# A change to a kernel

A Trainium2 kernel in raw Bass. Each change is traced through the code before it is run; then its result is given, and at the end why.

## The inputs

From the reference program:

~~~python
D_MODEL = 1024
BATCH = 1
SEQ = 1024
DEPTH = 2
N_MIXERS = 2
HEAD_DIM = 64
ROPE_THETA = 500000.0
ROT_DIM = HEAD_DIM // 4
DIL_GROUPS = ((128, 1), (512, 4), (2048, 16))
DIL_HEADS = 4
N_DIL_HEADS = len(DIL_GROUPS) * DIL_HEADS
DIL_WIDTH = N_DIL_HEADS * HEAD_DIM
WIN_BLOCK = 64
MEM_LEN = 256
MEM_HEADS = 4
MEM_WIDTH = MEM_HEADS * HEAD_DIM
MLA_HEADS = 8
MLA_NOPE = 64
MLA_ROPE = 32
MLA_V = 64
Q_LORA = 256
KV_LORA = 128
MLA_Q_BLOCK = 128
N_GROUPS = 4
EXPERTS_PER_GROUP = 8
N_EXPERTS = N_GROUPS * EXPERTS_PER_GROUP
TOP_K = 2
D_EXPERT = 512
MOE_BLOCK = 128
LN_EPS = 1e-5
RMS_EPS = 1e-6
NEG_INF = -1e30
ALPHA = (2 * DEPTH) ** 0.25
BETA = (8 * DEPTH) ** -0.25
N_A_LAYERS = (DEPTH + 1) // 2
N_B_LAYERS = DEPTH // 2
A_IN_WIDTH = 3 * DIL_WIDTH + MEM_WIDTH
B_IN_WIDTH = Q_LORA + KV_LORA + MLA_ROPE + MEM_WIDTH
A_OUT_IN = DIL_HEADS * HEAD_DIM + MEM_WIDTH
B_OUT_IN = MLA_HEADS * MLA_V + MEM_WIDTH
kernel_name = "hybrid_dilated_mla_hmoe_encoder"
def setup_inputs(seed: int = 0) -> dict:
    key = jax.random.key(seed)
    ks = iter(jax.random.split(key, 32))
    def nrm(shape, scale):
        return jax.random.normal(next(ks), shape, jnp.float32) * scale
    D = D_MODEL
    return {
        "x": nrm((BATCH, SEQ, D), 1.0),
        "mem": nrm((BATCH, MEM_LEN, D), 1.0),
        "a_w_in": nrm((N_A_LAYERS, D, A_IN_WIDTH), D ** -0.5),
        "a_w_out": nrm((N_A_LAYERS, A_OUT_IN, D), A_OUT_IN ** -0.5 * BETA),
        "b_w_in": nrm((N_B_LAYERS, D, B_IN_WIDTH), D ** -0.5),
        "b_q_norm": 1.0 + nrm((N_B_LAYERS, Q_LORA), 0.02),
        "b_w_qb": nrm((N_B_LAYERS, Q_LORA, MLA_HEADS * (MLA_NOPE + MLA_ROPE)), Q_LORA ** -0.5),
        "b_kv_norm": 1.0 + nrm((N_B_LAYERS, KV_LORA), 0.02),
        "b_w_kvb": nrm((N_B_LAYERS, KV_LORA, MLA_HEADS * (MLA_NOPE + MLA_V)), KV_LORA ** -0.5),
        "b_w_out": nrm((N_B_LAYERS, B_OUT_IN, D), B_OUT_IN ** -0.5 * BETA),
        "mem_w_kv": nrm((DEPTH, D, 2 * MEM_WIDTH), D ** -0.5),
        "ln_mix_g": 1.0 + nrm((DEPTH, D), 0.02),
        "ln_mix_b": nrm((DEPTH, D), 0.02),
        "ln_ffn_g": 1.0 + nrm((DEPTH, D), 0.02),
        "ln_ffn_b": nrm((DEPTH, D), 0.02),
        "router_w_grp": nrm((DEPTH, D, N_GROUPS), D ** -0.5),
        "router_b_grp": nrm((DEPTH, N_GROUPS), 0.01),
        "router_w_exp": nrm((DEPTH, D, N_EXPERTS), D ** -0.5),
        "router_b_exp": nrm((DEPTH, N_EXPERTS), 0.01),
        "exp_w_gate": nrm((DEPTH, N_EXPERTS, D, D_EXPERT), D ** -0.5),
        "exp_w_up": nrm((DEPTH, N_EXPERTS, D, D_EXPERT), D ** -0.5),
        "exp_w_down": nrm((DEPTH, N_EXPERTS, D_EXPERT, D), D_EXPERT ** -0.5 * BETA),
    }
def setup_inputs(seed=0):
    import zlib
    import numpy as np
    out = dict(_drawn_inputs(seed))
    spreads = {}
    factors = {'b_q_norm': 8.0, 'b_kv_norm': 8.0, 'router_b_grp': 7.754, 'router_b_exp': 7.27}
    for name, (base, spread) in spreads.items():
        noise = np.random.default_rng([zlib.crc32(name.encode()), seed]).standard_normal(out[name].shape)
        drawn = base * np.exp(spread * noise) if base else spread * noise
        out[name] = __import__('jax').numpy.asarray(drawn.astype(out[name].dtype))
    for name, factor in factors.items():
        out[name] = (out[name] * factor).astype(out[name].dtype)
    return out
~~~

## The kernel

This version passes the check below. Parts that the changes do not touch are left out, as marked.

~~~python
import numpy as np
from contextlib import ExitStack
import concourse.bass as bass
from concourse import mybir
F32 = mybir.dt.float32
I32 = mybir.dt.int32
ALU = mybir.AluOpType
ACT = mybir.ActivationFunctionType
AX = mybir.AxisListType
P = 128
D = 1024
S = 1024
DEPTH = 2
KT = D // P
TT = S // P
HALF = 512
DH = 64
DIL_GROUPS = ((128, 1), (512, 4), (2048, 16))
NG = len(DIL_GROUPS)
GH = 4
GW = GH * DH
PADW = S + 2 * DH
MEM = 256
# ... lines 24 to 38 left out
WIDE, NARROW = 64, 32
CAP = WIDE + NARROW
# ... lines 41 to 45 left out
VW = GH * DV
OSTR = VW + GH
PART = 4096
def build(nc, io):
    with ExitStack() as ctx:
        def sb(name, shape, dt=F32):
            return ctx.enter_context(nc.sbuf_tensor(name, shape, dt))
        def sem(name):
            return ctx.enter_context(nc.semaphore(name))
# ... lines 55 to 57 left out
        km_t = sb("mem_keys_t", [P, 2, MEM])
        v_mem = sb("mem_values", [P, 2, VW])
        ln_gb = sb("ln_gb", [P, 2, D])
# ... lines 61 to 69 left out
        mean_var = sb("ln_mean_var", [P, TT, 2])
        std = sb("ln_std", [P, TT])
        rstd = sb("ln_rstd", [P, TT, 2])
# ... lines 73 to 87 left out
        ps = ctx.enter_context(nc.psum_tensor("banks", [P, 8, HALF], F32))
# ... lines 89 to 97 left out
        def by_head(v):
            return v.rearrange("p a (h c) -> p a h c", c=DV)
        def ring_at(kb, *shape):
            return at(kb, *shape, base=ring)
        X = at(0, TT, D)
# ... lines 103 to 116 left out
        mem_w = [at(0, KT, 2 * GW), ring_at(48, KT, 2 * GW)]
        mem_t = [at(16, KT, MEM), ring_at(64, KT, MEM)]
# ... lines 119 to 136 left out
        xs = at(32, 2, D)
        xs_t = [at(40, KT, CAP), at(44, KT, CAP)]
# ... lines 139 to 141 left out
        ys = at(56, 2, D)
# ... lines 143 to 147 left out
        slot_d = [nc.dram_tensor(f"overflow_rows_{l}", [SLOTS + CAP, 2], I32).ap() for l in range(DEPTH)]
        y_d = [nc.dram_tensor(f"expert_out_{l}", [2 * S, D], F32).ap() for l in range(DEPTH)]
        consts_in = sem("consts_in")
        infos_in = sem("infos_in")
        zeroed = sem("zeroed")
# ... lines 153 to 158 stand in the diff
        mem_kv_dve = sem("mem_kv_dve")
        x_in = [sem("x_in0"), sem("x_in1")]
        x_rest_in = [sem("x_rest_in0"), sem("x_rest_in1")]
        w_in = [sem("w_in0"), sem("w_in1")]
# ... lines 163 to 204 left out
        rs_step = sem("rstd_step")
        rs_done = sem("rstd_done")
        norm_done = sem("norm_done")
# ... lines 208 to 213 stand in the diff
        xt_dve = sem("xt_dve")
        r_ps = sem("router_ps")
        r_out = sem("router_out")
# ... lines 217 to 239 left out
        y_act = sem("y_act")
        y_dve = sem("y_dve")
        ys_out = [sem("ys_out0"), sem("ys_out1")]
# ... lines 243 to 258 left out
        lat_scaled = sem("lat_scaled")
        lat_ps = sem("lat_ps")
        lat_t = sem("lat_t")
        head_act = sem("head_act")
# ... lines 263 to 269 stand in the diff
            eng.sem_inc(fenced, 1)
        LAYER_UNITS = [NG * TT + TT, MLA_H * TT + TT]
        unit0 = {(0, g): g * TT for g in range(NG)}
# ... lines 273 to 288 left out
        def pipeline(eng, step, begun=False, before_last=None):
# ... lines 290 to 294 left out
            with eng.Fori(1, (TT - 2) // 2) as i:
# ... lines 296 to 299 left out
                before_last()
            step((0, TT), False, False, True)
        def straight(step, begun=False):
# ... lines 303 to 310 stand in the diff
        def plus(v, k):
            return (v[0], v[1] + k)
        def idx(v):
            return 2 * v[0] + v[1]
        def early(v, n):
            return isinstance(v[0], int) and idx(v) < n
# ... lines 317 to 320 left out
        def kv_of(layer, g):
            return (km_t, v_mem, qm_t) if g == "mem" else (k_t, v_a, q_t)
# ... lines 323 to 376 left out
        before = at(52, TT + 1, NE)
        hot_ids = at(48, 2, TT, 2, NE)
        hot_slot = at(56, 2, TT, CAP)
        @block.sync
# ... lines 381 to 388 stand in the diff
                if g == 1:
                    sp.wait_ge(mem_proj, 1)
                if g == 2:
                    sp.wait_ge(dve_full, 8)
                    sp.wait_ge(act_full, 13)
                w = io["a_w_in"][0].rearrange("(k p) n -> p k n", p=P)
                def weights(j):
                    return sp.dma_start(w_a[b][:, j], w[:, :, j * NG * GW + g * GW:j * NG * GW + (g + 1) * GW])
                src = io["x_t"][g].rearrange("(k p) n -> p k n", p=P)
                first = DH + HALF
                weights(0).then_inc(w_in[b], 16)
# ... lines 400 to 403 left out
                if g == 0:
                    sp.wait_ge(mem_proj, 1)
                    sp.dma_start(w_qm_a, w[:, :, 3 * NG * GW:]).then_inc(wqm_in, 16)
            def rope_loads(g):
                if g > 0:
                    sp.wait_ge(probs_t, g * TT)
                sp.dma_start(rope_a, io["rope_a"][g].rearrange("c p n -> p c n")).then_inc(rope_in, 16)
            def mask_load(m, b, units=0):
                if units > 0:
                    sp.wait_ge(masked, units)
                sp.dma_start(masked_by[:, b], io["masks"][m]).then_inc(mask_in[b], 16)
# ... lines 415 to 433 left out
            sp.dma_start(ident[:], io["ident"]).then_inc(consts_in, 16)
            sp.dma_start(tri[:], io["tri"]).then_inc(consts_in, 16)
            sp.dma_start(infos[:], io["infos"]).then_inc(infos_in, 16)
            mask_load(0, 0)
            mask_load(1, 1)
            for l in range(DEPTH):
                sp.dma_start(slot_d[l], io["nowhere"]).then_inc(slots_cleared, 16)
# ... lines 441 to 461 left out
            sp.dma_start(X, io["x"].rearrange("(t p) d -> p t d", p=P)).then_inc(x_res_in, 16)
            sp.dma_start(w_out[0], io["a_w_out"][0].rearrange("(k p) n -> p k n", p=P)).then_inc(wout_in, 16)
            def gb_loads(i, names, l):
                if i > 0:
                    sp.wait_ge(x_ready, i * (TT - 1))
                    sp.wait_ge(x_last, i)
                for c, n in enumerate(names):
                    sp.dma_start(ln_gb[:, c], io[n][l:l + 1].to_broadcast([P, D])).then_inc(gb_in, 16)
            def router_loads(l):
# ... lines 471 to 473 left out
                sp.dma_start(w_router[:, :, 0:N_GRP], io["router_w_grp"][l].rearrange("(k p) n -> p k n", p=P)).then_inc(router_in, 16)
# ... lines 475 to 485 left out
            def expert_phase(l):
# ... lines 487 to 518 left out
                if l == 1:
                    sp.wait_ge(ov[0]["xs"], 16)
                sp.dma_start(over_idx[0:CAP], slot_d[l][0:CAP]).then_inc(o["idx"], 16)
# ... lines 522 to 529 left out
                with sp.If(n_over > 0):
                    with sp.Fori(0, n_over) as j:
                        e = sp.value_load(over_i[0:1, bass.ds(j, 1)], min_val=0, max_val=NE - 1)
                        sp.wait_ge(gu_ps, NE * (l + 1) - (l == 1))
                        for m in range(2):
                            sp.dma_start(part_rows(OVER_SLOTS[l][m]), part_src(l, m, e)).then_inc(o["w_in"], 16)
                        sp.wait_ge(down_ps, NE * (l + 1) - (l == 1))
                        sp.dma_start(part_rows(OVER_SLOTS[l][2]), part_src(l, 2, e)).then_inc(o["w_in"], 16)
                        sp.wait_ge(o["out"], 16 * j + 16)
                        sp.dma_start(over_idx[0:CAP], slot_d[l][bass.ds(j * CAP + CAP, CAP)]).then_inc(o["idx"], 16)
# ... lines 540 to 542 left out
                for b in range(2):
                    sp.wait_ge(ys_out[b], 256 * (l + 1))
# ... lines 545 to 556 left out
            sp.dma_start(w_v, io["b_w_kvb"][0].rearrange("p (h c) -> p h c", c=2 * DH)[:, :, DH:]).then_inc(b_in, 16)
            sp.dma_start(rope_b[DH:QKB], io["rope_b"].rearrange("c p n -> p c n")).then_inc(b_in, 16)
            sp.dma_start(rms_g[:], io["b_norms"]).then_inc(b_in, 16)
            def head_weights(h, hb, first):
# ... lines 561 to 563 left out
                sp.dma_start(w_q_head[:, hb], io["b_w_qb"][0].rearrange("(k p) n -> p k n", p=P)[:, :, bass.ds(h * QKB, QKB)]).then_inc(hw_in[hb], 16)
                sp.dma_start(w_k_head[:, hb], io["b_w_kvb"][0][:, bass.ds(h * 2 * DH, DH)]).then_inc(hw_in[hb], 16)
# ... lines 566 to 570 left out
            sp.dma_start(w_out[1], io["b_w_out"][0].rearrange("(k p) n -> p k n", p=P)).then_inc(wout_in, 16)
# ... lines 572 to 576 left out
            for t in range(TT):
                wait_tokens(sp, 3, t)
                sp.dma_start(io["out"][t * P:(t + 1) * P], X[:, t]).then_inc(out_stored, 16)
            sp.wait_ge(out_stored, 16 * TT)
        @block.gpsimd
        def _(pool):
# ... lines 583 to 586 left out
            for v in (v_a, v_mem[:]):
                last = nc.gpsimd.memset(by_head(v)[:, :, :, DH:], 1.0)
# ... lines 589 to 599 left out
            def norm_scale(i, store_to=None):
                pool.wait_ge(gb_in, 32 * (i + 1))
                for t in range(TT):
                    n = i * (TT - 1) + t + 1
# ... lines 604 to 611 stand in the diff
            def experts(l):
                pool.wait_ge(r_ps, TT * (l + 1))
                nc.gpsimd.memset(xs[:], 0.0).then_inc(zeroed, 1)
# ... lines 615 to 621 left out
                def gather(e, n, b, first=False):
# ... lines 623 to 625 left out
                    nc.gpsimd.tensor_copy(g_idx[0:CAP, b:b + 1], idx_all[0:CAP, 0, bass.ds(e, 1)]).then_inc(idx_set, 1)
                    pool.wait_ge(idx_set, gathers_copy(e))
                    fence(pool)
                    pool.indirect_dma_start(xs[0:CAP, b], None, x1_d[l][:, :],
                                            bass.IndirectOffsetOnAxis(ap=g_idx[0:CAP, b:b + 1], axis=0),
                                            bounds_check=S - 1, oob_is_err=False).then_inc(xs_in[b], 16)
                def scatter(e, n, b, first=False):
                    if not first:
                        pool.wait_ge(ys_out[b], 16 * n)
                    nc.gpsimd.tensor_copy(s_idx[0:CAP, b:b + 1], idx_all[0:CAP, 1, bass.ds(e, 1)]).then_inc(idx_set, 1)
                    pool.wait_ge(idx_set, scatters_copy(e))
                    pool.wait_ge(y_act, 2 * n + b + 1)
                    pool.wait_ge(y_dve, 2 * n + b + 1)
                    fence(pool)
                    pool.indirect_dma_start(y_d[l][:, :], bass.IndirectOffsetOnAxis(ap=s_idx[0:CAP, b:b + 1], axis=0),
                                            ys[0:CAP, b], None, bounds_check=2 * S - 1, oob_is_err=False).then_inc(ys_out[b], 16)
# ... lines 642 to 657 left out
                for t in range(TT):
                    for k in range(2):
                        pool.indirect_dma_start(slot_d[l][:, :], bass.IndirectOffsetOnAxis(ap=slots_i[:, t, k:k + 1], axis=0),
                                                infos[:, t, k, :], None, bounds_check=SLOTS - 1, oob_is_err=False).then_inc(o["slots"], 16)
                scatter(NE - 4, n0 + NE // 2 - 2, 0)
                def over_gather(n):
                    pool.wait_ge(o["idx"], 16 * n + 16)
                    fence(pool)
                    pool.indirect_dma_start(xs[0:CAP, 0], None, x1_d[l][:, :],
                                            bass.IndirectOffsetOnAxis(ap=over_idx[0:CAP, 0:1], axis=0),
                                            bounds_check=S - 1, oob_is_err=False).then_inc(o["xs"], 16)
# ... lines 669 to 671 left out
                    scatter(e, n0 + e // 2, e % 2)
                pool.wait_ge(o["xs"], 16)
                n_over = pool.value_load(over_i[0:1, NOVER:NOVER + 1], min_val=0, max_val=NOVER)
# ... lines 675 to 680 stand in the diff
                        over_gather(j + 1)
                        pool.wait_ge(o["xs"], 16 * j + 32)
                        fence(pool)
# ... lines 684 to 693 left out
            norm_scale(3)
        @block.tensor
        def _(pe):
# ... lines 697 to 706 stand in the diff
                        last = mm(ps[:, 7, j * GW:(j + 1) * GW], mem_t[l][:, k, j * P:(j + 1) * P], mem_w[l][:, k, GW:], k == 0, k == KT - 1)
                last.then_inc(mem_proj, 1)
            na, nd = [0], [0]
            def for_act(cols, products):
                n = na[0]
                if n >= 2:
                    pe.wait_ge(act_free, n - 1)
                for k, (l_, r_) in enumerate(products):
                    last = mm(ps[:, 4 + n % 2, 0:cols], l_, r_, k == 0, k == len(products) - 1)
                last.then_inc(act_full, 1)
                na[0] += 1
            def for_dve(products):
# ... lines 719 to 721 left out
                for k, (l_, r_) in enumerate(products):
                    last = mm(ps[:, n % 4, :], l_, r_, k == 0, k == KT - 1)
                last.then_inc(dve_full, 1)
                nd[0] += 1
            def group_projection(g):
                b = g % 2
                uses = g // 2 + 1
                pe.wait_ge(w_in[b], 16 * uses)
# ... lines 730 to 732 left out
                for n, (j, h) in enumerate(QK_ORDER):
                    if n == 2:
                        pe.wait_ge(x_rest_in[b], 32 * uses)
# ... lines 736 to 741 stand in the diff
                    c0 = t * P + (0 if g == 0 else DH)
                    for_act(GW, [(x_t[b][:, k, c0:c0 + P], w_a[b][:, 2, k]) for k in range(KT)])
                if g == 0:
                    pe.wait_ge(wqm_in, 16)
                    for j in range(2):
                        for h in range(2):
                            if j == 1 and h == 1:
                                attention_step(0, g)((0, -1), True, False, False)
                            c0 = DH + h * HALF
                            for_act(HALF, [(w_qm_a[:, k, j * P:(j + 1) * P], x_t[b][:, k, c0:c0 + HALF]) for k in range(KT)])
            def attention_step(layer, g):
                keys, vals, queries = kv_of(layer, g)
                u0 = unit0[(layer, g)]
                def step(v, ahead, now, behind):
                    if ahead:
# ... lines 757 to 764 left out
                        if u0 > 0 or not early(w, 2):
                            pe.wait_ge(probs, u0 + idx(w) - 1)
# ... lines 767 to 799 left out
            def group_attention(layer, g):
# ... lines 801 to 804 left out
                else:
                    pe.wait_ge(mem_kv_act, layer + 1)
                    pe.wait_ge(mem_kv_dve, layer + 1)
# ... lines 808 to 907 left out
            def experts(l):
# ... lines 909 to 927 left out
                def down_of(e, n, b):
                    pe.wait_ge(ht_out, n0 + e + 1)
                    if not (isinstance(e, int) and n0 + e == 0):
                        pe.wait_ge(y_act, n0 + e)
# ... lines 932 to 953 left out
                pe.wait_ge(y_act, n0 + NE)
# ... lines 955 to 957 left out
                with pe.If(n_over > 0):
                    with pe.Fori(0, n_over) as j:
                        pe.wait_ge(o["xs"], 16 * j + 16)
                        row_transposes(0).then_inc(o["pe_steps"], 1)
                        pe.wait_ge(o["w_in"], 48 * j + 48)
                        pe.wait_ge(o["dve_steps"], 4 * j + 1)
                        gate_up([part_view(OVER_SLOTS[l][m]) for m in range(2)], xs_t[0]).then_inc(o["pe_steps"], 1)
                        pe.wait_ge(o["dve_steps"], 4 * j + 2)
                        hidden_transposes().then_inc(o["pe_steps"], 1)
# ... lines 967 to 972 stand in the diff
                pe.nop()
            def expert_sums():
                pe.wait_ge(diag_done, 1)
                for t in range(TT):
# ... lines 977 to 979 left out
                    for h in range(2):
                        for k in range(2):
                            last = mm(ps[:, 2 * (t % 4) + h], gate_diag[:, t, k], y_all[:, t, k, h * HALF:(h + 1) * HALF], k == 0, k == 1)
                    last.then_inc(sum_ps, 1)
            def token_latents(t):
# ... lines 985 to 988 left out
                for_act(LAT, [(XT[:, k, t * P:(t + 1) * P], w_in_b[:, k, 0:LAT]) for k in range(KT)])
# ... lines 990 to 1005 left out
            def head_projection(h, j):
# ... lines 1007 to 1017 left out
                elif j == 2:
                    for half in range(2):
                        mm(ps[half * DH:(half + 1) * DH, 7, :], w_k_head[:, hb],
                           ckv_t[:, half * HALF:(half + 1) * HALF]).then_inc(head_ps, 1)
# ... lines 1022 to 1090 left out
            pe.wait_ge(mem_kv_act, 2)
            pe.wait_ge(mem_kv_dve, 2)
# ... lines 1093 to 1105 left out
        def _(act):
            na = [0]
            def copy_out(dst):
                n = na[0]
                act.wait_ge(act_full, n + 1)
                src = ps[:, 4 + n % 2, 0:dst.shape[-1]]
                nc.scalar.copy(dst, src).then_inc(act_free, 1)
# ... lines 1113 to 1119 stand in the diff
                for t in range(9 if g == 0 else 8):
                    n = na[0]
                    act.wait_ge(act_full, n + 1)
                    nc.scalar.copy(by_head(v_a)[:, t, :, 0:DH], ps[:, 4 + n % 2, 0:GW].rearrange("p (h c) -> p h c", h=GH)).then_inc(act_free, 1)
                    na[0] += 1
                if g == 0:
                    for j in range(2):
                        for h in range(2):
                            copy_out(qm_t[:, j, h * HALF:(h + 1) * HALF])
            def group_attention(layer, g):
# ... lines 1130 to 1132 left out
                def step(v, ahead, now, behind):
                    if now:
                        u = u0 + idx(v)
# ... lines 1136 to 1139 left out
                        if nch == 2:
                            nc.scalar.copy(prob_t[:, b, 0:HALF], ps[:, 4]).then_inc(pt_act, 1)
# ... lines 1142 to 1153 left out
                    if behind and g != "mem":
                        x = plus(v, -1)
                        b = x[1] % 2
                        act.wait_ge(pv, u0 + idx(x) + 1)
                        if not (g == 0 and early(x, 2)):
                            act.wait_ge(o_stored[b], STORED0[g] + STORED_PER[g] * after(x, b))
                        nc.scalar.copy(o_stage[:, b, 0:VW], ps[:, 6 + b, 0:VW]).then_inc(o_out, 1)
# ... lines 1161 to 1164 left out
            def std_and_norm(i, t):
                n = i * TT + t + 1
                act.wait_ge(mv_done, n)
                nc.scalar.activation(std[:, t:t + 1], mean_var[:, t, 1:2], ACT.Sqrt, bias=eps[:, 0:1]).then_inc(sd_done, 1)
                act.wait_ge(rs_done, n)
                nc.scalar.activation(X[:, t], X[:, t], ACT.Identity, bias=rstd[:, t, 1:2], scale=rstd[:, t, 0:1]).then_inc(norm_done, 1)
            def token_copies(i, t):
                n = i * TT + t + 1
                act.wait_ge(xt_ps, n)
                nc.scalar.copy(XT[:, 0:4, t * P:(t + 1) * P], ps[:, 6].rearrange("p (a b) -> p a b", a=4)).then_inc(xt_act, 1)
            def out_projection(l):
                def mix_copy(t):
# ... lines 1177 to 1180 left out
                    nc.scalar.copy(mix_t[:, t % 2, 0:n].rearrange("p a b -> p (a b)"), ps[:, 4, 0:n * P]).then_inc(mixt_act, 1)
# ... lines 1182 to 1189 left out
            def routing(l):
# ... lines 1191 to 1196 left out
                nc.scalar.activation(X, X, ACT.Copy, scale=ALPHA).then_inc(x_scaled, 1)
            def silu():
                both = ps[:, 2:4].rearrange("p a b -> p (a b)")[:, 0:6 * P].rearrange("p (c u n) -> p c u n", c=3, u=2)
                return nc.scalar.activation(sil, both[:, :, 0], ACT.Silu)
            def experts(l):
                n0 = NE * l
                r0 = RING_USES * l
                def silu_of(e):
                    act.wait_ge(gu_ps, n0 + e + 1)
                    silu().then_inc(silu_done, 1)
                def rows_out(e, b, n):
                    act.wait_ge(down_ps, n0 + e + 1)
                    if not (isinstance(n, int) and n == 0):
                        act.wait_ge(ys_out[b], 16 * n)
                    for g in range(2):
                        nc.scalar.copy(ys[WIDE:CAP, b, g * 256:(g + 1) * 256], ps[NARROW * g:NARROW * g + NARROW, 7, 0:256])
                    nc.scalar.copy(ys[0:WIDE, b, 0:HALF], ps[0:WIDE, 6]).then_inc(y_act, 1)
# ... lines 1214 to 1216 left out
                        silu_of(2 * i + 1 + b)
                        rows_out(2 * i + b, b, r0 + i)
                silu_of(NE - 1)
# ... lines 1220 to 1231 stand in the diff
            def raw_latents(t):
                n = na[0]
                act.wait_ge(act_full, n + 1)
# ... lines 1235 to 1237 left out
                for c, (lo, hi) in enumerate(((0, QL), (QL, QL + KVL))):
                    nc.scalar.activation(square[:, t % 2, lo:hi], ps[:, bank, lo:hi], ACT.Square, accum_out=rms_ss[:, t, c:c + 1])
                nc.scalar.copy(latent[:, t], ps[:, bank, 0:LAT]).then_inc(act_free, 1)
                na[0] += 1
            def latent_norms():
                act.wait_ge(act_free, PC["B"][0] + TT)
                for c, width in enumerate((QL, KVL)):
                    last = nc.scalar.activation(rms_ss[:, :, c], rms_ss[:, :, c], ACT.Sqrt, bias=eps[:, 1:2], scale=1.0 / width)
                last.then_inc(rms_std, 1)
                for j in range(2):
                    for h in range(2):
                        copy_out(qm_t[:, j, h * HALF:(h + 1) * HALF])
                act.wait_ge(b_in, 48)
                for t in range(TT):
# ... lines 1252 to 1256 left out
                    nc.scalar.copy(k_rot[DH:QKB, t * P:(t + 1) * P], ps[DH:QKB, bank + 1, 0:P]).then_inc(lat_t, 1)
                for t in range(TT):
                    copy_out(v_b[:, t])
            def head_copy(h, j):
# ... lines 1261 to 1264 left out
                half = j - 2 if j > 2 else 0
                nc.scalar.copy(dst, ps[half * DH:(half + 1) * DH, 7]).then_inc(head_act, 1)
            def latent_attention():
# ... lines 1268 to 1279 left out
                def turned(u, hd):
# ... lines 1281 to 1283 left out
                    nc.scalar.copy(prob_t[:, hd, 0:HALF], ps[:, 4]).then_inc(pt_act, 1)
# ... lines 1285 to 1324 left out
        def _(dve):
# ... lines 1326 to 1330 left out
                return link
            merge_link = chain(mstep, [0])
            route_link = chain(rstep, [0])
            ln_link = chain(rs_step, [0])
            def mem_values(l):
                dve.wait_ge(mem_proj, l + 1)
                nc.vector.tensor_copy(by_head(v_mem[:])[:, :, :, 0:DH], ps[:, 7].rearrange("p (a h c) -> p a h c", a=2, h=GH)).then_inc(mem_kv_dve, 1)
            swap_a = [(i + 8) % 16 if i < 16 else i for i in range(32)]
            swap_b = [(i + 16) % 32 for i in range(32)]
            def group_rope(g):
                dve.wait_ge(rope_in, 16 * (g + 1))
                if g > 0:
                    dve.wait_ge(scores, g * TT)
                    dve.wait_ge(pv, g * TT)
                for m, (j, h) in enumerate(QK_ORDER):
# ... lines 1346 to 1348 left out
                    cols = slice(h * HALF, (h + 1) * HALF)
                    dve.wait_ge(dve_full, n + 1)
                    nc.vector.stream_shuffle(rope_tmp[:, 2 * b], bank, swap_a).then_inc(rope_a_s, 1)
                    nc.vector.tensor_tensor(rope_tmp[:, 2 * b + 1], bank, rope_a[:, 0, cols], ALU.mult).then_inc(rope_b_s, 1)
                    dve.wait_ge(rope_a_s, n + 1)
                    nc.vector.tensor_tensor(rope_tmp[:, 2 * b], rope_tmp[:, 2 * b], rope_a[:, 1, cols], ALU.mult).then_inc(rope_c_s, 1)
                    dve.wait_ge(rope_b_s, n + 1)
                    dve.wait_ge(rope_c_s, n + 1)
                    dst = q_t[:, j, cols] if j < 2 else k_t[:, j - 2, DH + h * HALF:DH + (h + 1) * HALF]
                    nc.vector.tensor_tensor(dst, rope_tmp[:, 2 * b], rope_tmp[:, 2 * b + 1], ALU.add).then_inc(dve_free, 1)
            def group_attention(layer, g):
# ... lines 1360 to 1362 left out
                def step(v, ahead, now, behind):
                    if ahead:
# ... lines 1365 to 1385 left out
                        dve.wait_ge(masked, staged0[(layer, g)] + idx(x) + 1)
                        nc.vector.tensor_scalar(neg_max[:, b], stat[:, b, 0], -SCALE_A, None, ALU.mult).then_inc(max_ready, 1)
                    if now:
# ... lines 1389 to 1393 left out
                        if nch == 2:
                            nc.vector.tensor_copy(prob_t[:, b, HALF:], ps[:, 5]).then_inc(pt_dve, 1)
# ... lines 1396 to 1398 left out
                    if behind and g == "mem":
                        x = plus(v, -1)
                        b = x[1] % 2
                        dve.wait_ge(pv, u0 + idx(x) + 1)
                        sums = ps[:, 6 + b, 0:VW].rearrange("p (h c) -> p h c", h=GH)
                        nc.vector.reciprocal(recip_den[:, b].rearrange("p (h a) -> p h a", a=1), sums[:, :, DH:]).then_inc(den_ready, 1)
                        dve.wait_ge(den_ready, DEN0[layer] + idx(x) + 1)
                        off = GW if layer == 0 else 0
                        nc.vector.tensor_tensor(
                            mix[layer][:, bass.ds(idx(x), 1), off:off + GW].rearrange("p a (h c) -> p (a h) c", h=GH),
                            sums[:, :, 0:DH],
                            recip_den[:, b].rearrange("p (h a) -> p h a", a=1).to_broadcast([P, GH, DH]), ALU.mult).then_inc(o_out, 1)
# ... lines 1411 to 1434 left out
            def merge():
                for t in range(TT):
                    for g in range(NG):
                        o = part(t, g)
                        wt = merge_e[:, t, g].rearrange("p (h a) -> p h a", a=1).to_broadcast([P, GH, DH])
                        last = nc.vector.tensor_tensor(o, o, wt, ALU.mult)
                    merge_link(last)
                    m2 = mix[0][:, t, 0:GW].rearrange("p (h c) -> p h c", h=GH)
                    merge_link(nc.vector.tensor_tensor(m2, part(t, 0), part(t, 1), ALU.add))
                    nc.vector.tensor_tensor(m2, m2, part(t, 2), ALU.add).then_inc(mix_done, 1)
            def tile_stats(i, t):
                n = i * TT + t
                dve.wait_ge(z_done, n + 1)
                for h in range(2):
                    last = nc.vector.bn_stats(stats[:, t % 2, h], X[:, t, h * HALF:(h + 1) * HALF])
                last.then_inc(st_done, 1)
                dve.wait_ge(st_done, n + 1)
                nc.vector.bn_aggr(mean_var[:, t], stats[:, t % 2]).then_inc(mv_done, 1)
# ... lines 1453 to 1460 stand in the diff
                dve.wait_ge(norm_done, (i + 1) * TT)
                nc.vector.tensor_tensor(X[:, t], X[:, t], ln_gb[:, 0], ALU.mult).then_inc(last_gmul, 1)
                dve.wait_ge(last_gmul, i + 1)
                nc.vector.tensor_tensor(X[:, t], X[:, t], ln_gb[:, 1], ALU.add).then_inc(x_last, 1)
# ... lines 1465 to 1468 left out
            def out_projection(l):
# ... lines 1470 to 1473 left out
                for t in range(TT + 3):
                    if t >= 3:
                        token_copies(i, t - 3)
                    if t < TT:
                        dve.wait_ge(y_ps, l * TT + t + 1)
                        nc.vector.scalar_tensor_tensor(out=X[:, t], in0=X[:, t], scalar=ALPHA,
                                                       in1=ps[:, 2 * (t % 2):2 * (t % 2) + 2].rearrange("p a b -> p (a b)"),
                                                       op0=ALU.mult, op1=ALU.add).then_inc(z_done, 1)
                    if t >= 3:
                        dve.wait_ge(r_ps, l * TT + t - 2)
                        nc.vector.tensor_tensor(logits[:, t - 3], ps[:, 5, 256:256 + NR], b_router[:], ALU.add).then_inc(r_out, 1)
# ... lines 1485 to 1490 left out
            def routing(l):
# ... lines 1492 to 1532 left out
                for k in range(2):
                    V.tensor_tensor(hot_slot[:, k], bc(rank[:, k], CAP),
                                    T_SLOT.rearrange("p (a n) -> p a n", a=1).to_broadcast([P, TT, CAP]), ALU.is_equal).then_inc(index_hot, 1)
# ... lines 1536 to 1544 left out
                V.tensor_scalar(idx_all[0:CAP].rearrange("p c e -> p (c e)"), ps[0:CAP, 2, 0:2 * NE], float(NOWHERE), None, ALU.add).then_inc(route_done, 1)
            def overflow_plan(l):
# ... lines 1547 to 1570 left out
                V.tensor_scalar(slots_i[:].rearrange("p t k -> p k t"), over_slot, float(-CAP), None, ALU.add).then_inc(over_done, 1)
            def experts(l):
# ... lines 1573 to 1584 left out
                def wide_out(b, g):
                    return V.tensor_copy(ys[0:WIDE, b, g * HALF:(g + 1) * HALF], ps[WIDE * g:WIDE * g + WIDE, 6])
# ... lines 1587 to 1596 left out
                def rows_out(e, b, n):
                    dve.wait_ge(down_ps, n0 + e + 1)
                    if not (isinstance(n, int) and n == 0):
                        dve.wait_ge(ys_out[b], 16 * n)
                    for g in range(2, 4):
                        narrow_out(b, g)
                    wide_out(b, 1).then_inc(y_dve, 1)
# ... lines 1604 to 1627 left out
                for b in range(2):
                    dve.wait_ge(ys_out[b], 16 * 16 * (l + 1))
                dve.wait_ge(over_done, l + 1)
                n_over = dve.value_load(over_i[0:1, NOVER:NOVER + 1], min_val=0, max_val=NOVER)
                with dve.If(n_over > 0):
                    with dve.Fori(0, n_over) as j:
                        dve.wait_ge(o["pe_steps"], 4 * j + 1)
                        rows_copy(0).then_inc(o["dve_steps"], 1)
                        dve.wait_ge(o["pe_steps"], 4 * j + 2)
                        dve.wait_ge(o["silu"], j + 1)
                        gated().then_inc(o["dve_steps"], 1)
# ... lines 1639 to 1647 stand in the diff
                dve.nop()
            def expert_sum(t, b):
                nc.vector.scalar_tensor_tensor(out=X[:, t], in0=y_in[:, b, 0], scalar=gates[:, t, 0:1], in1=X[:, t],
                                               op0=ALU.mult, op1=ALU.add).then_inc(fz, 1)
                dve.wait_ge(fz, t + 1)
                nc.vector.scalar_tensor_tensor(out=X[:, t], in0=y_in[:, b, 1], scalar=gates[:, t, 1:2], in1=X[:, t],
                                               op0=ALU.mult, op1=ALU.add).then_inc(z_done, 1)
            def combine(l):
                i = 2 * l + 1
                dve.wait_ge(x_scaled, l + 1)
                for t in range(TT + 3):
                    if t < TT:
                        b = t % 2
                        if l == 1:
                            dve.wait_ge(sum_ps, t + 1)
                            nc.vector.tensor_tensor(X[:, t], X[:, t], ps[:, 2 * (t % 4):2 * (t % 4) + 2].rearrange("p a b -> p (a b)"),
                                                    ALU.add).then_inc(z_done, 1)
# ... lines 1665 to 1668 left out
                        if l == 0 and t == 0:
                            mem_values(1)
                    if 1 <= t < TT + 1:
# ... lines 1672 to 1677 stand in the diff
                V = nc.vector
                dve.wait_ge(rms_std, 1)
                V.reciprocal(rms_ss[:], rms_ss[:]).then_inc(rms_r, 1)
                dve.wait_ge(rms_r, 1)
                for t in range(TT):
                    V.tensor_scalar(latent[:, t, 0:QL], latent[:, t, 0:QL], rms_ss[:, t, 0:1], None, ALU.mult)
                    V.tensor_scalar(latent[:, t, QL:QL + KVL], latent[:, t, QL:QL + KVL], rms_ss[:, t, 1:2], None, ALU.mult).then_inc(lat_scaled, 1)
                dve.wait_ge(lat_t, TT)
                dve.wait_ge(b_in, 48)
                rows = slice(DH, QKB)
                step = chain(k_rot_step, [0])
                for h in range(2):
                    cols = slice(h * HALF, (h + 1) * HALF)
                    step(V.stream_shuffle(rope_tmp_b[rows, 0], k_rot[rows, cols], swap_b))
                    step(V.tensor_tensor(rope_tmp_b[rows, 0], rope_tmp_b[rows, 0], rope_b[rows, 1, cols], ALU.mult))
                    step(V.tensor_tensor(rope_tmp_b[rows, 1], k_rot[rows, cols], rope_b[rows, 0, cols], ALU.mult))
# ... lines 1694 to 1697 left out
            def head_rope(h, j):
# ... lines 1699 to 1705 left out
                V.tensor_tensor(rope_tmp_b[rows, 1], ps[rows, 7], rope_b[rows, 0, cols], ALU.mult).then_inc(hr_b, 1)
                dve.wait_ge(hr_a, n)
                V.tensor_tensor(rope_tmp_b[rows, 0], rope_tmp_b[rows, 0], rope_b[rows, 1, cols], ALU.mult).then_inc(hr_c, 1)
                dve.wait_ge(hr_b, n)
                dve.wait_ge(hr_c, n)
                V.tensor_tensor(q_heads[h % 4][rows, cols], rope_tmp_b[rows, 0], rope_tmp_b[rows, 1], ALU.add).then_inc(head_dve, 1)
            def latent_attention():
# ... lines 1713 to 1717 left out
                def maximum(u, hd):
                    n = 2 * u + hd
                    dve.wait_ge(scores, u0 + n + 1)
                    V.tensor_reduce(stat[:, hd, 0, 0:1], ps[:, 2 * hd:2 * hd + 2].rearrange("p a b -> p (a b)"), AX.X, ALU.max).then_inc(row_max, 1)
                    dve.wait_ge(row_max, n + 1)
                    V.tensor_scalar(neg_max[:, hd, 0:1], stat[:, hd, 0, 0:1], -SCALE_B, None, ALU.mult).then_inc(max_ready, 1)
                def turned(u, hd):
                    dve.wait_ge(probs_t, u0 + 2 * u + hd + 1)
                    dve.wait_ge(pv, u0 + 2 * u)
                    V.tensor_copy(prob_t[:, hd, HALF:], ps[:, 5]).then_inc(pt_dve, 1)
# ... lines 1728 to 1730 left out
                for u in range(PAIR_UNITS):
# ... lines 1732 to 1745 left out
                    V.tensor_tensor(mla_t[:, m, t * P:(t + 1) * P], ps[:, 6, 0:P], recip_t[:], ALU.mult).then_inc(o_out, 2)
# ... lines 1747 to 1821 left out
def kernel(**inputs):
# ... lines 1823 to 1837 left out
    io, arrays = {}, {}
    for n, v in a.items():
        arrays[f"in_{n}"] = v
        io[n] = nc.dram_tensor(f"in_{n}", v.shape, mybir.dt.from_np(v.dtype), kind="ExternalInput").ap()
    io["out"] = nc.dram_tensor("out_x", (S, D), F32, kind="ExternalOutput").ap()
# ... lines 1843 to 1845 left out
~~~

## The check

Each version is built for the chip and then run in the instruction-level simulator with its race detector on. The run must end, and the outputs must be finite and agree with the reference within bounds. A version can fail by a data race, a semaphore race, a deadlock, NaN or inf, wrong values, a read of memory that it has not written, or a refusal by the build. The simulator fills memory that was never written with NaN and refuses most reads of bytes that still belong to an earlier tile.

## Change 1, to the kernel above

~~~diff
--- before.py
+++ after.py
@@ -153,6 +153,7 @@
         fenced = sem("fenced")
         slots_cleared = sem("slots_cleared")
         mem_in = sem("mem_in")
+        mem_rest_in = sem("mem_rest_in")
         mem_v_in = sem("mem_value_weights_in")
         mem_proj = sem("mem_proj")
         mem_kv_act = sem("mem_kv_act")
@@ -208,6 +209,7 @@
         gmul_done = sem("gmul_done")
         x_ready = sem("x_ready")
         x_last = sem("x_last_ready")
+        x_shifted = sem("x_shifted_by_dve")
         last_gmul = sem("last_gmul_done")
         xt_ps = sem("xt_ps")
         xt_act = sem("xt_act")
@@ -263,7 +265,7 @@
         head_dve = sem("head_dve")
         out_stored = sem("out_stored")
         ov = [{n: sem(f"ov{l}_{n}") for n in
-               ("w_in", "slots", "idx", "xs", "pe_steps", "silu", "dve_steps", "out")}
+               ("w_in", "slots", "idx", "xs", "pe_steps", "silu", "dve_steps", "y_act", "out")}
               for l in range(DEPTH)]
         block = ctx.enter_context(nc.Block())
         def fence(eng):
@@ -303,8 +305,13 @@
             for u in range(-1, TT + 1):
                 if u >= 0 or not begun:
                     step((0, u), u + 1 < TT, 0 <= u < TT, u >= 1)
+        SHIFT_ON_DVE = (1, 3, 5)
         def wait_tokens(eng, i, t):
-            if t < TT - 1:
+            if i == 3 and t in SHIFT_ON_DVE:
+                eng.wait_ge(x_shifted, SHIFT_ON_DVE.index(t) + 1)
+            elif i == 3 and t < TT - 1:
+                eng.wait_ge(x_ready, i * (TT - 1) + t + 1 - sum(o < t for o in SHIFT_ON_DVE))
+            elif t < TT - 1:
                 eng.wait_ge(x_ready, i * (TT - 1) + t + 1)
             else:
                 eng.wait_ge(x_last, i + 1)
@@ -381,8 +388,9 @@
         def _(sp):
             def mem_loads(l):
                 w = io["mem_w_kv"][l].rearrange("(k p) n -> p k n", p=P)
-                sp.dma_start(mem_t[l], io["mem_t"].rearrange("(k p) n -> p k n", p=P)).then_inc(mem_in, 16)
-                sp.dma_start(mem_w[l][:, :, 0:GW], w[:, :, 0:GW]).then_inc(mem_in, 16)
+                for ks, landed in ((slice(0, KT // 2), mem_in), (slice(KT // 2, KT), mem_rest_in)):
+                    sp.dma_start(mem_t[l][:, ks], io["mem_t"].rearrange("(k p) n -> p k n", p=P)[:, ks]).then_inc(landed, 16)
+                    sp.dma_start(mem_w[l][:, ks, 0:GW], w[:, ks, 0:GW]).then_inc(landed, 16)
                 sp.dma_start(mem_w[l][:, :, GW:], w[:, :, GW:]).then_inc(mem_v_in, 16)
             def group_loads(g):
                 b = g % 2
@@ -604,8 +612,9 @@
                     if t < TT - 1:
                         pool.wait_ge(norm_done, i * TT + t + 1)
                         nc.gpsimd.tensor_tensor(X[:, t], X[:, t], ln_gb[:, 0], ALU.mult).then_inc(gmul_done, 1)
-                        pool.wait_ge(gmul_done, n)
-                        nc.gpsimd.tensor_tensor(X[:, t], X[:, t], ln_gb[:, 1], ALU.add).then_inc(x_ready, 1)
+                        if not (i == 3 and t in SHIFT_ON_DVE):
+                            pool.wait_ge(gmul_done, n)
+                            nc.gpsimd.tensor_tensor(X[:, t], X[:, t], ln_gb[:, 1], ALU.add).then_inc(x_ready, 1)
                     if store_to is not None:
                         wait_tokens(pool, i, t)
                         pool.dma_start(store_to[t * P:(t + 1) * P], X[:, t]).then_inc(x1_stored, 16)
@@ -675,6 +684,7 @@
                 with pool.If(n_over > 0):
                     with pool.Fori(0, n_over) as j:
                         pool.wait_ge(o["dve_steps"], 4 * j + 4)
+                        pool.wait_ge(o["y_act"], j + 1)
                         fence(pool)
                         pool.indirect_dma_start(y_d[l][:, :], bass.IndirectOffsetOnAxis(ap=over_idx[0:CAP, 1:2], axis=0),
                                                 ys[0:CAP, 0], None, bounds_check=2 * S - 1, oob_is_err=False).then_inc(o["out"], 16)
@@ -697,10 +707,11 @@
             def mm(out, lhsT, rhs, start=True, stop=True):
                 return nc.tensor.matmul(out, lhsT, rhs, start=start, stop=stop)
             def mem_projection(l):
-                pe.wait_ge(mem_in, 32 * (l + 1))
-                for j in range(2):
-                    for k in range(KT):
-                        mm(ps[:, 6, j * MEM:(j + 1) * MEM], mem_w[l][:, k, j * P:(j + 1) * P], mem_t[l][:, k], k == 0, k == KT - 1)
+                for half, landed in enumerate((mem_in, mem_rest_in)):
+                    pe.wait_ge(landed, 32 * (l + 1))
+                    for j in range(2):
+                        for k in range(4 * half, 4 * half + 4):
+                            mm(ps[:, 5 + j, 0:MEM], mem_w[l][:, k, j * P:(j + 1) * P], mem_t[l][:, k], k == 0, k == KT - 1)
                 pe.wait_ge(mem_v_in, 16 * (l + 1))
                 for j in range(2):
                     for k in range(KT):
@@ -736,6 +747,7 @@
                     c0 = DH + h * HALF
                     for_dve([(w_a[b][:, j // 2, k, (j % 2) * P:(j % 2 + 1) * P], x_t[b][:, k, c0:c0 + HALF]) for k in range(KT)])
                 pe.wait_ge(wv_in[b], 16 * uses)
+                pe.wait_ge(mem_kv_act, 1)
                 for t in range(9 if g == 0 else 8):
                     if g > 0 and t == 7:
                         attention_step(0, g)((0, -1), True, False, False)
@@ -967,6 +979,7 @@
                         pe.wait_ge(o["dve_steps"], 4 * j + 3)
                         down(part_view(OVER_SLOTS[l][2])).then_inc(o["pe_steps"], 1)
                         pe.wait_ge(o["dve_steps"], 4 * j + 4)
+                        pe.wait_ge(o["y_act"], j + 1)
                         fence(pe)
                 with pe.Else():
                     pe.nop()
@@ -1113,7 +1126,7 @@
                 na[0] += 1
             def mem_keys(l):
                 act.wait_ge(mem_proj, l + 1)
-                nc.scalar.copy(km_t[:], ps[:, 6].rearrange("p (a b) -> p a b", a=2)).then_inc(mem_kv_act, 1)
+                nc.scalar.copy(km_t[:], ps[:, 5:7, 0:MEM]).then_inc(mem_kv_act, 1)
             def group_values(g):
                 if g > 0:
                     act.wait_ge(pv, g * TT)
@@ -1220,12 +1233,18 @@
                 for b in range(2):
                     rows_out(NE - 2 + b, b, r0 + NE // 2 - 1)
                 o = ov[l]
+                for b in range(2):
+                    act.wait_ge(ys_out[b], 16 * 16 * (l + 1))
                 act.wait_ge(over_done, l + 1)
                 n_over = act.value_load(over_i[0:1, NOVER:NOVER + 1], min_val=0, max_val=NOVER)
                 with act.If(n_over > 0):
                     with act.Fori(0, n_over) as j:
                         act.wait_ge(o["pe_steps"], 4 * j + 2)
                         silu().then_inc(o["silu"], 1)
+                        act.wait_ge(o["pe_steps"], 4 * j + 4)
+                        for g in range(2):
+                            nc.scalar.copy(ys[WIDE:CAP, 0, g * 256:(g + 1) * 256], ps[NARROW * g:NARROW * g + NARROW, 7, 0:256])
+                        nc.scalar.copy(ys[0:WIDE, 0, 0:HALF], ps[0:WIDE, 6]).then_inc(o["y_act"], 1)
                 with act.Else():
                     act.nop()
                 act.nop()
@@ -1453,8 +1472,7 @@
             def tile_rstd(i, t):
                 dve.wait_ge(sd_done, i * TT + t + 1)
                 ln_link(nc.vector.reciprocal(rstd[:, t, 0:1], std[:, t:t + 1]))
-                nc.vector.scalar_tensor_tensor(out=rstd[:, t, 1:2], in0=mean_var[:, t, 0:1], scalar=-1.0, in1=rstd[:, t, 0:1],
-                                               op0=ALU.mult, op1=ALU.mult).then_inc(rs_done, 1)
+                nc.vector.tensor_scalar(rstd[:, t, 1:2], mean_var[:, t, 0:1], rstd[:, t, 0:1], -1.0, ALU.mult, ALU.mult).then_inc(rs_done, 1)
             def last_scale(i):
                 t = TT - 1
                 dve.wait_ge(gb_in, 32 * (i + 1))
@@ -1639,9 +1657,8 @@
                         dve.wait_ge(o["pe_steps"], 4 * j + 3)
                         hidden_copy().then_inc(o["dve_steps"], 1)
                         dve.wait_ge(o["pe_steps"], 4 * j + 4)
-                        for g in range(4):
+                        for g in range(2, 4):
                             narrow_out(0, g)
-                        wide_out(0, 0)
                         wide_out(0, 1).then_inc(o["dve_steps"], 1)
                 with dve.Else():
                     dve.nop()
@@ -1672,6 +1689,9 @@
                         tile_rstd(i, t - 1)
                     if t == TT:
                         last_scale(i)
+                    if l == 1 and t - 3 in SHIFT_ON_DVE:
+                        dve.wait_ge(gmul_done, i * (TT - 1) + t - 2)
+                        nc.vector.tensor_tensor(X[:, t - 3], X[:, t - 3], ln_gb[:, 1], ALU.add).then_inc(x_shifted, 1)
                     if l == 0 and t >= 3:
                         token_copies(i, t - 3)
             def latent_norms():
~~~

### Trace

1. The hunks, in order.
- New semaphores `mem_rest_in`, `x_shifted`, `o["y_act"]`.
- `wait_tokens`: for i == 3, tiles 1, 3, 5 wait on `x_shifted`, tiles 2, 4, 6 on a reduced `x_ready` count.
- `mem_loads`: `mem_t` and the key half of `mem_w` load in two k halves, on `mem_in` and `mem_rest_in`.
- `norm_scale`: Pool skips the bias add for i == 3, t in (1, 3, 5).
- Pool overflow loop: waits on `o["y_act"]` before the scatter.
- `mem_projection`: key groups move from bank 6 (two column halves) to banks 5 and 6, interleaved by k half.
- `group_projection`: PE waits `mem_kv_act` >= 1 before `for_act`.
- PE overflow loop: waits on `o["y_act"]`.
- `mem_keys`: reads `ps[:, 5:7, 0:MEM]`.
- ACT overflow: waits `ys_out`, then copies banks 7 and 6 into `ys[:, 0]`.
- `tile_rstd`: `tensor_scalar` replaces `scalar_tensor_tensor`.
- DVE overflow: drops `narrow_out` 0 and 1, and `wide_out(0, 0)`.
- `combine`: DVE adds the bias on tiles 1, 3, 5 for l == 1.

2. Memory loads. Each of `mem_in` and `mem_rest_in` gets two DMAs per layer, 32 in all, and PE waits `32 * (l + 1)`, the full count. Half 0 uses k 0..3, matching `slice(0, 4)`, and half 1 uses k 4..7. The value projection reads all of `mem_t` after both waits. Counts and slices agree.

3. Accumulation. Does j = 1's `start` clear j = 0's bits? The Trainium skill, "PSUM — Partial Sum Buffer", says a first matmul clears bits only in its own bank. j = 0 is in bank 5 and j = 1 in bank 6, each with start at k = 0 and stop at k = 7, so the groups are independent. The source `[128, 2, 256]` matches `km_t` `[P, 2, MEM]`.

4. Bank 5 in layer 0. `for_act` writes `4 + n % 2`, so bank 5 at n = 1. The new `pe.wait_ge(mem_kv_act, 1)` precedes the first `for_act`, and the increment rides on the copy. `for_dve` uses banks 0..3. A deadlock would need ACT to run `mem_keys(0)` after `group_values(0)`; that call order is left out.

5. Bank 5 in layer 1. `mem_values(1)` is called in `combine(0)` at t == 0 and blocks DVE on `mem_proj` >= 2. So `mem_projection(1)` runs before most of that combine. Earlier readers of bank 5 in the printed code are the DVE `logits` add and the attention copies. The PE later passes waits behind `y_dve`/`y_act` counts, far after those. Whether `hidden_transposes` uses bank 5 is left out. Later writers are `token_latents` through `for_act`. Those read `XT`, which ACT's `token_copies` writes from bank 6 transposes. Bank 6 already held the keys, so its reuse needed `mem_kv_act` >= 2, and `pe.wait_ge(mem_kv_act, 2)` is printed. One copy reads both banks, so that wait covers bank 5 if it precedes the first bank-5 write; its position is left out.

6. `x_ready` counts. After i = 0..2 the value is 21. In i = 3 Pool adds for t = 0, 2, 4, 6, giving 22, 23, 24, 25. The waits are: t = 0, 21+1-0 = 22; t = 2, 24-1 = 23; t = 4, 26-2 = 24; t = 6, 28-3 = 25. `x_shifted` waits are 1, 2, 3 for tiles 1, 3, 5. Tile 7 keeps `x_last` >= 4. `gb_loads(3)` waits on 21, unchanged. Every count is reached exactly.

7. DVE shift. For l = 1, i = 3, the add runs at t = 4, 6, 8 on tiles 1, 3, 5. It waits `gmul_done` >= 21 + t - 2, which is 23, 25, 27. Pool's n is 21 + tile + 1, which is 23, 25, 27 for those tiles. `ln_gb[:, 1]` is covered because Pool waited `gb_in` >= 128 before that multiply. Is there a cycle? The multiply of tile 1 needs `norm_done`, which needs `tile_rstd(3, 1)`, issued at t = 2, before t = 4. Tile 5 needs the one at t = 6, before t = 8. At t = 8 the add follows `last_scale`, which needs only `tile_rstd(3, 7)`, issued just above. No cycle forms.

8. Pool neighbours. With the wait on `gmul_done` removed for tile 1, the multiply on tile 2 follows directly, on different bytes. The add on tile 2 waits for 24. Only Pool increments `gmul_done`, one instruction at a time by 1. The same pattern of back-to-back increments and a counted wait is sound if Pool completes each instruction across all cores in order; each core handles its share in FIFO order, so count 23 implies tile 1's multiply finished.

9. `tile_rstd`. It computes (mean × rstd) × -1, the same value. The first scalar is an fp32 `[P, 1]` SBUF pointer and the second an immediate, all from partition 0. `ln_link` is still called on the reciprocal; the body of `chain` is left out.

10. Overflow copies, bank use. After `pe_steps` >= 4j+4, ACT reads bank 7 partitions 0..31 and 32..63, and bank 6 partitions 0..63. DVE reads `wide_out(0, 1)`, bank 6 partitions 64..127, and `narrow_out` 2 and 3, whose body is left out. The quadrants are the split that `rows_out` uses: ACT in 0..63, DVE in 64..127. The same skill page says different quadrants of one bank do not collide. The union of writes covers `ys[0:96, 0]` fully. PE's next `down` waits on `y_act` >= j+1, and so does the scatter. ACT's increment is on its last copy, in a strict FIFO queue.

11. Overflow copies, reuse of `ys[:, 0]`. At j = 0, ACT waits `ys_out[b]` >= 256(l+1), the same total that SP and DVE use, so the regular scatters are complete. Those scatters need `y_act`/`y_dve` counts from earlier `rows_out` calls and the `over_done` chain on DVE, and nothing that ACT issues after its wait, so ACT's wait does not block them. At j = 1, does ACT overwrite before scatter 0 lands? The chain is: SP waits `o["out"]` >= 16, loads `over_idx`; Pool waits `o["idx"]` >= 32, gathers; PE waits `o["xs"]` >= 32, then increments `pe_steps` up to 8; ACT waits for 8. The order holds transitively.

12. Semaphore races in the loop. `o["y_act"]` has one incrementer, and its increment j+2 needs `pe_steps` 4j+8, after PE's own wait for j+1. It also needs Pool's gather j+1, after Pool's wait. No wait can be overtaken.

13. Weighing. No printed line yields a certain fault. The riskiest new access is the key projection into bank 5, closed in layer 0 by `pe.wait_ge(mem_kv_act, 1)`. In layer 1 it rests on waits whose placement is left out, so a bank race there remains the leading possible failure. The forecast is a pass.

Verdict before the run: it passes the check (chance of passing: 66 in 100).

### Result

The version passed the check. It also gave the right result on a Trainium2 chip.

## Why change 1 passed

A near version failed with a data race:

~~~text
PsumBankConflict: PSUM bank conflict (core 0): Activation READ(banks) and the earlier DVE READ(banks) both use PSUM bank 6, partitions 0-31, and nothing orders them: the earlier instruction is DVE instruction #1 and engine Activation is only synchronized with DVE instructions through #0.
Prior Instruction I-8916 : DVE TensorCopy wait:S[mem_proj]>=1 out=[dt.float32@mem_values_set:[[520, 128], [65, 8], [1, 64]]] in=[dt.float32@banks_set+3328:[[4096, 128], [512, 2], [1, 256]]]  update:S[mem_kv_dve]++1
[cut]
~~~

From that version to this one (the hunks that bear on the fault; one other is left out):

~~~diff
--- before.py
+++ after.py
@@ -712,9 +712,9 @@
                     for j in range(2):
                         for k in range(4 * half, 4 * half + 4):
-                            mm(ps[:, 6 + j, 0:MEM], mem_w[l][:, k, j * P:(j + 1) * P], mem_t[l][:, k], k == 0, k == KT - 1)
+                            mm(ps[:, 5 + j, 0:MEM], mem_w[l][:, k, j * P:(j + 1) * P], mem_t[l][:, k], k == 0, k == KT - 1)
                 pe.wait_ge(mem_v_in, 16 * (l + 1))
                 for j in range(2):
                     for k in range(KT):
-                        last = mm(ps[:, 6 + j, MEM:MEM + GW], mem_t[l][:, k, j * P:(j + 1) * P], mem_w[l][:, k, GW:], k == 0, k == KT - 1)
+                        last = mm(ps[:, 7, j * GW:(j + 1) * GW], mem_t[l][:, k, j * P:(j + 1) * P], mem_w[l][:, k, GW:], k == 0, k == KT - 1)
                 last.then_inc(mem_proj, 1)
             na, nd = [0], [0]
@@ -748,4 +748,5 @@
                     for_dve([(w_a[b][:, j // 2, k, (j % 2) * P:(j % 2 + 1) * P], x_t[b][:, k, c0:c0 + HALF]) for k in range(KT)])
                 pe.wait_ge(wv_in[b], 16 * uses)
+                pe.wait_ge(mem_kv_act, 1)
                 for t in range(9 if g == 0 else 8):
                     if g > 0 and t == 7:
@@ -1126,5 +1127,5 @@
             def mem_keys(l):
                 act.wait_ge(mem_proj, l + 1)
-                nc.scalar.copy(km_t[:], ps[:, 6:8, 0:MEM]).then_inc(mem_kv_act, 1)
+                nc.scalar.copy(km_t[:], ps[:, 5:7, 0:MEM]).then_inc(mem_kv_act, 1)
             def group_values(g):
                 if g > 0:
@@ -1351,5 +1354,5 @@
             def mem_values(l):
                 dve.wait_ge(mem_proj, l + 1)
-                nc.vector.tensor_copy(by_head(v_mem[:])[:, :, :, 0:DH], ps[:, 6:8, MEM:MEM + GW].rearrange("p a (h c) -> p a h c", h=GH)).then_inc(mem_kv_dve, 1)
+                nc.vector.tensor_copy(by_head(v_mem[:])[:, :, :, 0:DH], ps[:, 7].rearrange("p (a h c) -> p a h c", a=2, h=GH)).then_inc(mem_kv_dve, 1)
             swap_a = [(i + 8) % 16 if i < 16 else i for i in range(32)]
             swap_b = [(i + 16) % 32 for i in range(32)]
~~~

The most fragile place is the choice of PSUM banks for the memory projection. Splitting the key matmuls by k half keeps both j groups open at once, and both have a `start` over all 128 partitions, so each needs its own bank. This version uses `ps[:, 5 + j, 0:MEM]` and leaves the values in `ps[:, 7, ...]`.

`mem_keys` on ScalarE and `mem_values` on VectorE both wait only on `mem_proj`, so nothing orders them. The Trainium skill, "PSUM — Partial Sum Buffer", states the deciding rule: two engines on one bank and quadrant collide, read against read included, even at disjoint columns. Here ScalarE reads `ps[:, 5:7, 0:MEM]` and VectorE reads `ps[:, 7]`, so they share no bank. The original kernel was protected the same way, with banks 6 and 7.

The near version packed keys and values into the two column halves of banks 6 and 7. Its message names the VectorE copy that updates `mem_kv_dve`, at offset 3328 = 6 × 512 + 256, and an Activation read of bank 6. The diff shows that `mem_keys` read `ps[:, 6:8, 0:MEM]` in that version, with no wait on VectorE. Message and skill agree.

Bank 5 is also `for_act`'s bank at n = 1. `pe.wait_ge(mem_kv_act, 1)` holds that write until the copy completes. No run of a version with bank 5 and without that wait is shown.

The trace in hindsight. Two statements are too narrow. Step 5 names only the DVE `logits` add and the attention copies as earlier readers of bank 5, but the ScalarE copies in `copy_out` and `group_values` read `ps[:, 4 + n % 2]`, which is bank 5 at odd n. Step 7 says that `last_scale` needs only `tile_rstd(3, 7)`, but it also waits on `gb_in`; `gb_loads(3)` needs only counts from i = 0 to 2, so there is still no cycle. The conclusions of the other steps agree with the printed code. Steps 3 and 4 decided the forecast: one bank per open key group, and the wait on `mem_kv_act` before `for_act`. The counts hold on recount: 22 to 25 for `x_ready`, and 23, 25, 27 for `gmul_done`.

The trace missed one check. It never set ScalarE's read of banks 5 and 6 against VectorE's unordered read of bank 7 in `mem_values`, which is the pair that broke the near version.

Steps 4, 5, 9 and 10 rested on left-out lines. The simulator run found no deadlock and no race in what it executed. The printed result does not show how many overflow trips ran, if any, so steps 10 to 12 rest on the code.

To carry over. When a change moves a matmul output to other PSUM banks, list by bank and quadrant every engine released by the same semaphore, readers included, and then the next TensorE writer of each new bank. Disjoint columns do not separate two engines.
